# A change to a kernel

A Trainium2 kernel in raw Bass. Each change is traced through the code before it is run; then its result is given, and at the end why.

## The inputs

From the reference program:

~~~python
D_MODEL = 1024
BATCH = 1
SEQ = 256
DEPTH = 2
CHUNK = 64
N_META = 16
D_MIX = D_MODEL
D_POOL = D_MIX // 4
D_CONV = D_MIX // 4
D_RET = D_MIX - D_POOL - D_CONV
POOL_WINDOWS = (2, 4, 8, 16)
N_POOL_GROUPS = len(POOL_WINDOWS)
POOL_GROUP = D_POOL // N_POOL_GROUPS
CONV_WIDTH = 31
RET_HEADS = 4
RET_HEAD_DIM = D_RET // RET_HEADS
ROPE_BASE = 10000.0
D_FF = ((8 * D_MODEL // 3 + 63) // 64) * 64
D_IN = D_POOL + 2 * D_CONV + 4 * D_RET
DEEPNORM_ALPHA = (2.0 * DEPTH) ** 0.25
DEEPNORM_BETA = (8.0 * DEPTH) ** -0.25
LN_EPS = 1e-5
HEAD_DIM = 64
Q_BLOCK = 128
EPS = 1e-6
NEG_INF = -1e30
A_HEADS = 8
A_PATTERNS = ((128, 1), (512, 4), (2048, 16))
B_HEADS = 4
B_DK = 64
B_DV = 128
B_GATE_RANK = 16
B_GATE_TAU = 16.0
B_CHUNK = 64
C_HEADS = 8
C_KV_HEADS = 2
C_WINDOW = 128
D_HEADS = 8
D_Q_RANK = 384
D_KV_RANK = 256
D_NOPE = 64
D_ROPE = 32
D_V = 64
D_FF_2 = -(-8 * D_MODEL // (3 * 256)) * 256
L0_IN = sum(L0_IN_SIZES)
L0_MIX = A_HEADS * HEAD_DIM + B_HEADS * B_DV
def setup_inputs(seed=0):
    out = dict(first_inputs(seed))
    for name, value in second_inputs(seed + 1).items():
        if name != "x":
            out[name + "_2"] = value
    return out
def setup_inputs(seed=0):
    import zlib
    import numpy as np
    out = dict(_drawn_inputs(seed))
    spreads = {}
    factors = {'conv_db': 3.476,
     'conv_ln_b': 6.91,
     'norm_ffn_post_2': 3.329,
     'gla_norm_2': 3.473,
     'mla_q_norm_2': 8.0,
     'mla_kv_norm_2': 7.509}
    for name, (base, spread) in spreads.items():
        noise = np.random.default_rng([zlib.crc32(name.encode()), seed]).standard_normal(out[name].shape)
        drawn = base * np.exp(spread * noise) if base else spread * noise
        out[name] = __import__('jax').numpy.asarray(drawn.astype(out[name].dtype))
    for name, factor in factors.items():
        out[name] = (out[name] * factor).astype(out[name].dtype)
    return out
~~~

## The kernel

This version passes the check below. Parts that the changes do not touch are left out, as marked.

~~~python
from contextlib import ExitStack
import numpy as np
import concourse.bass as bass
from concourse import mybir
F32 = mybir.dt.float32
F32R = mybir.dt.float32r
I32 = mybir.dt.int32
ALU = mybir.AluOpType
ACT = mybir.ActivationFunctionType
AX = mybir.AxisListType
P = 128
D = 1024
KD = D // P
META = 16
SEQ = 256
T = META + SEQ
# ... lines 17 to 20 left out
RMS_EPS = 1e-6
HEADS = 4
TAPS = 31
KTOK = [(0, 128), (128, 128), (256, 16)]
UP_BLOCKS = 2 * KD
DOWN_BLOCKS = FT
SLOT = DOWN_BLOCKS * P
FFN_CHUNKS = FT + KD
# ... lines 29 to 34 stand in the diff
IN_ORDER = [2, 3, 4, 5, 0, 1] + list(range(6, 22))
BRANCH_FFN, BRANCH_MIX = 0.5 / ALPHA, 1.0 / ALPHA
U = T + 2
DEFER_UP, DEFER_IN = 4, 3
LAST_NORM = (LAYERS - 1, 2)
V_LN, V_PSC, V_CDB, V_CG, V_CB, V_GN, V_DW = 0, 48, 50, 52, 54, 56, 60
NV = V_DW + 2 * TAPS
U_ING, U_INB, U_RMS, U_GATEB, U_GLAN, U_QN, U_KVN = 0, 8, 16, 80, 82, 83, 86
NU = 88
class Seen:
    def __init__(self):
        self.n = {}
    def at(self, sem, ahead):
        return self.n.get(sem.name, 0) + ahead
    def skip(self, sem, by):
        self.n[sem.name] = self.n.get(sem.name, 0) + by
    def next(self, sem, by=1):
        self.skip(sem, by)
        return self.at(sem, 0)
# ... lines 54 to 81 left out
def forward(nc, a):
    with ExitStack() as ctx:
# ... lines 84 to 86 left out
        S = SEQ
# ... lines 88 to 116 left out
        wgb = place("wgb", [P, 2 * DEFER_IN, 2])
# ... lines 118 to 120 left out
        acc = place("acc", [P, T])
# ... lines 122 to 128 left out
        inv_count = place("inv_count", [P, 2, T])
# ... lines 130 to 141 left out
        one = placer(region((ghi_at + KD * T4, glo_at), (glo_at + KD * T4, g_end), (late_end, limit)))
        xpad = one("xpad", [P, 2, 16 + T])
        upad = one("upad", [P, 2, TAPS - 1 + T])
        ca = one("ca", [P, 2, T])
        cg = one("cg", [P, 2, T])
        qk_raw = one("qk_raw", [P, 2, T])
        qk_swap = one("qk_swap", [P, 2, T])
        qT = one("qT", [P, HEADS, T])
        kT = one("kT", [P, HEADS, T])
        conv_y = one("conv_y", [P, 2, T])
        conv_t = one("conv_t", [P, 2, T])
# ... lines 153 to 158 stand in the diff
        smalls = placer(region((sq_at, sq_at + KD * T4)))
        sqb = smalls("sqb", [P, 2, T])
        acc2 = smalls("acc2", [P, T])
        m0 = smalls("m0", [P, T])
        mu = smalls("mu", [P, T])
        musq = smalls("musq", [P, T])
        win = [place(f"win{i}", [P, 2, 16 + T], offset=y_at + i * 2 * (16 + T) * 4) for i in range(3)]
# ... lines 166 to 179 left out
        both = placer(both_at)
# ... lines 181 to 217 left out
        def sem(name):
            return ctx.enter_context(nc.semaphore(name))
# ... lines 220 to 230 left out
        consts_loaded = sem("consts_loaded")
# ... lines 232 to 264 left out
        affine = sem("affine")
# ... lines 266 to 270 left out
        z_copied = sem("z_copied")
        rope_ready = sem("rope_ready")
        pool_in = sem("pool_in")
        pool_mixed = sem("pool_mixed")
        small_done = sem("small_done")
        conv_in = sem("conv_in")
        conv_mul = sem("conv_mul")
        conv_sum = sem("conv_sum")
        conv_done = sem("conv_done")
# ... lines 280 to 334 left out
        qd_roped = sem("qd_roped")
        kn_ready = sem("kn_ready")
        kn_copied = sem("kn_copied")
        vd_ready = sem("vd_ready")
        vd_copied = sem("vd_copied")
        kd_ready = sem("kd_ready")
        out_t = sem("out_t")
        out_c = sem("out_c")
# ... lines 343 to 348 stand in the diff
        def us(buf, k, lo=0, n=T):
            return buf[:, k * U + lo:k * U + lo + n]
        def ucol(buf, col):
            return buf[:].rearrange("p (k u) -> p k u", u=U)[:, :, col]
        def half(buf, hd, lo, n):
            return buf[64 * (hd % 2):64 * (hd % 2) + 64, hd // 2, lo:lo + n]
        def both_tiles(row):
            return row[:].rearrange("p (a n) -> p a n", a=1).broadcast_to([P, 2, T])
# ... lines 357 to 366 left out
        VALUES = range(14, 18)
# ... lines 368 to 370 left out
        def _(sp):
# ... lines 372 to 377 left out
            def load(src, blocks, ahead, pairs=0):
                slot = st.slot(ahead)
                sp.wait_ge(w_ready, st.value(ahead, pairs, 1))
                sp.dma_start(raw[:, slot, 0:blocks * P], src).then_inc(loaded[slot], 16)
            def ffn(i):
                for name, n, blocks in (("up_w", FT, UP_BLOCKS), ("down_w", KD, DOWN_BLOCKS)):
                    src = a[name].rearrange("f c p n -> (f c) p n")
                    ahead = 0
                    if i == 0 and name == "up_w":
                        half = UP_BLOCKS // 2 * P
                        sp.dma_start(raw[:, 0, 0:half], src[0, :, 0:half]).then_inc(half_loaded, 16)
                        sp.dma_start(raw[:, 0, half:2 * half], src[0, :, half:2 * half]).then_inc(loaded[0], 16)
                        load(src[1], blocks, 1)
                        ahead = 1
                    with sp.Fori(ahead, n // 2) as c:
                        for j in range(2):
                            load(src[bass.ds(c * 2 + i * n + j, 1)].rearrange("a p n -> (a p) n"), blocks, j, c)
                    st.c += n
            def straight(chunks):
                for i, (src, blocks) in enumerate(chunks):
                    load(src, blocks, i)
                st.c += len(chunks)
            for l in range(LAYERS):
                ffn(l * 2)
                straight([(a["in_w"][l, c, :, 0:n * KD * P], n * KD) for c, n in enumerate(IN_GROUPS)])
                straight([(a["out_w"][l, c], 2 * KD) for c in range(OUT_CHUNKS)])
                ffn(l * 2 + 1)
            straight([(a["even_w"][c, :, 0:n * KD * P], n * KD) for c, n in enumerate(EVEN_GROUPS)])
            straight([(a["out_w"][2, c], 2 * KD) for c in range(OUT_CHUNKS)])
            ffn(4)
            straight([(a["odd_w"][c, :, 0:n * KD * P], n * KD) for c, n in enumerate(ODD_GROUPS)])
# ... lines 409 to 418 left out
        def _(pool):
# ... lines 420 to 423 left out
            for dst, name in ((vec, "vec"), (decay, "decay"), (rope_cos, "rope_cos"),
                              (rope_sin, "rope_sin"), (inv_count, "inv_count"), (sinks, "sinks")):
                pool.dma_start(dst[:], a[name]).then_inc(consts_loaded, 16)
            def add_tiles(ready, source, n):
                for m in range(1, KD - 1):
                    pool.wait_ge(ready, seen.at(ready, m + 1))
                    if m > 1:
                        pool.wait_ge(acc_added, seen.next(acc_added))
                    pool.tensor_tensor(acc[:, 0:n], acc[:, 0:n] if m > 1 else source[:, 0, 0:n], source[:, m, 0:n],
                                       ALU.add).then_inc(acc_added if m < KD - 2 else acc_ready, 1)
                seen.skip(ready, KD)
            def residual_sums(taken):
                pool.wait_ge(affine, seen.next(affine, KD))
                pool.wait_ge(m0_copied, seen.next(m0_copied))
                for k in range(taken, KD):
                    pool.tensor_tensor(h[:, k, :], h[:, k, :], m0[:], ALU.subtract).then_inc(hm_ready, 1)
                for k in range(1, KD):
                    pool.wait_ge(y_ready, seen.at(y_ready, k + 1))
                    if k > 1:
                        pool.wait_ge(acc_added, seen.next(acc_added))
                    pool.tensor_tensor(acc[:], acc[:] if k > 1 else y[:, 0, :], y[:, k, :], ALU.add)\
                        .then_inc(acc_added if k < KD - 1 else acc_ready, 1)
                    pool.wait_ge(squared, seen.at(squared, k + 1))
                    if k > 1:
                        pool.wait_ge(acc2_added, seen.next(acc2_added))
                    pool.tensor_tensor(acc2[:], acc2[:] if k > 1 else sqb[:, 0, :], sqb[:, k % 2, :], ALU.add)\
                        .then_inc(acc2_added if k < KD - 1 else acc2_ready, 1)
                seen.skip(y_ready, KD)
                seen.skip(squared, KD)
            def normalise():
                pool.wait_ge(u_ready, seen.next(u_ready, KD))
                pool.wait_ge(mu_ready, seen.next(mu_ready))
                pairs = [y[:, 2 * j:2 * j + 2, :] for j in range(KD // 2)]
                for p in pairs:
                    pool.tensor_tensor(p, p, both_tiles(mu), ALU.subtract).then_inc(t1_ready, 1)
                pool.wait_ge(rstd_ready, seen.next(rstd_ready))
# ... lines 460 to 485 stand in the diff
                residual_sums(2)
                if l == LAYERS - 1:
                    for dst, name in ((rel_a, "rel_a"), (logc, "logc"), (rel_c, "rel_c"), (mask_d, "mask_d"),
                                      (tril, "tril"), (scan_m, "scan_m"), (gup, "gup"), (rcos, "rcos"),
                                      (rsin, "rsin")):
                        pool.dma_start(dst[:], a[name]).then_inc(tables_loaded, 16)
                normalise()
# ... lines 493 to 504 left out
            for units in (range(UN), range(UN, 3 * UN)):
                seen.skip(squared, KD)
                divide(units)
                add_tiles(squared, sq, S)
                seen.skip(squared, KD)
                add_tiles(squared, sq, S)
        @block.tensor
        def _(pe):
# ... lines 513 to 528 left out
            def output_sum(n):
                pe.wait_ge(acc_ready, seen.next(acc_ready))
                pe.matmul(ps[7][:, 0:n], ones[:], acc[:, 0:n], start=True, stop=False)
                seen.skip(y_ready, KD)
                pe.wait_ge(squared, seen.next(squared, KD))
                pe.matmul(ps[7][:, 0:n], ones[:], sq[:, KD - 1, 0:n], start=False, stop=True).then_inc(var_ready, 1)
            def shift():
                pe.wait_ge(y0_ready, seen.at(y0_ready, 1))
                pe.matmul(ps[6][:, 0:T], ones[:], y[:, 0, :], start=True, stop=True).then_inc(m0_ready, 1)
            def residual_sums():
                pe.wait_ge(acc_ready, seen.next(acc_ready))
                pe.matmul(ps[6][:, 0:T], ones[:], acc[:], start=True, stop=True).then_inc(mean_ready, 1)
                pe.wait_ge(acc2_ready, seen.next(acc2_ready))
                pe.matmul(ps[7][:, 0:T], ones[:], acc2[:], start=True, stop=True).then_inc(var_ready, 1)
                seen.skip(squared, KD)
# ... lines 544 to 561 left out
            def ffn(n=T, shifted=0, prelude=False):
                def up(i, j, c=None):
# ... lines 564 to 568 left out
                    pe.wait_ge(up_free, seen.at(up_free, i * 2 + (j + 1)))
                    if c is not None and c < shifted:
                        for e in range(2):
                            last = shifted_tile(ps[2 * j + e], slot, 2, e, (c, e) == (0, 0))
                    elif c == shifted:
# ... lines 574 to 580 left out
                def down(i, j):
                    slot = st.slot(j)
                    pe.wait_ge(w_ready, chunk_is_split(j, i))
                    if not isinstance(i, int) or i:
                        pe.wait_ge(y_ready, seen.at(y_ready, i * 2 + (j - 1)))
                    if isinstance(i, int) and (i, j) == (0, 0):
                        pe.wait_ge(g_ready, seen.at(g_ready, FT - 2))
                    for k in range(FT):
                        if isinstance(i, int) and (i, j, k) == (0, 0, FT - 2):
                            pe.wait_ge(g_ready, seen.at(g_ready, FT))
# ... lines 591 to 595 left out
                for c in range(shifted + 2):
                    up(c // 2, c % 2, c)
                with pe.Fori(shifted // 2 + 1, FT // 2) as i:
# ... lines 599 to 601 left out
                seen.skip(up_free, FT)
# ... lines 603 to 608 left out
                seen.skip(g_ready, FT)
                if n == T:
                    seen.skip(y_ready, KD)
                    seen.skip(y0_ready, 1)
# ... lines 613 to 624 left out
            def project_out(n=T):
                for c in range(1, OUT_CHUNKS):
                    pe.wait_ge(w_ready, chunk_is_split(c))
                    for e in range(2):
                        if n == T and c == 1:
                            pe.wait_ge(y0_ready, seen.at(y0_ready, e + 1))
                        else:
                            pe.wait_ge(y_ready, seen.at(y_ready, 2 * c + e - 1))
# ... lines 633 to 644 left out
            def in_tiles(sizes, order, by_token, tokens, banks, copied, n, between, shifted=0):
                z = 0
                def bank_is_free(z):
                    if z >= banks:
                        pe.wait_ge(copied, seen.at(copied, z - banks + 1))
# ... lines 650 to 702 left out
            for l in range(LAYERS):
# ... lines 704 to 706 left out
                pe.wait_ge(pool_in, seen.next(pool_in))
# ... lines 708 to 710 left out
                pe.wait_ge(conv_done, seen.next(conv_done, 2))
# ... lines 712 to 720 left out
                def scores(hd):
                    for t, (lo, m) in enumerate(KTOK):
                        n = 3 * hd + t
                        if n >= 4:
                            pe.wait_ge(ret_p, seen.at(ret_p, n - 3))
                        pe.matmul(ps[n % 4][0:m, 0:T], kT[:, hd, lo:lo + m], qT[:, hd, :],
                                  start=True, stop=True).then_inc(ret_s, 1)
                def values(hd):
                    if hd >= 2:
                        pe.wait_ge(ret_oc, seen.at(ret_oc, hd - 1))
                    for t, (lo, m) in enumerate(KTOK):
                        pe.wait_ge(ret_p, seen.at(ret_p, 3 * hd + t + 1))
# ... lines 733 to 735 left out
                def mean(hd):
                    if hd == 0:
                        pe.wait_ge(small_done, seen.next(small_done, 2))
                    else:
                        pe.wait_ge(ret_cent, seen.at(ret_cent, hd))
                    pe.wait_ge(ret_oc, seen.at(ret_oc, hd + 1))
                    pe.matmul(ps[6][:, 0:T], ones[:], o_c[:, hd, :], start=True, stop=True).then_inc(ret_mean, 1)
                def variance(hd):
                    if hd:
                        pe.wait_ge(ret_std, seen.at(ret_std, hd))
                    pe.wait_ge(ret_sqd, seen.at(ret_sqd, hd + 1))
# ... lines 747 to 945 left out
        def _(act):
# ... lines 947 to 954 left out
            def vcol(l, col):
                return vec[:, l, col:col + 1]
# ... lines 957 to 965 left out
            def shifted_tile(l, i, k):
# ... lines 967 to 975 left out
                if k >= 2:
                    act.wait_ge(acc2_added, seen.at(acc2_added, max(1, k - 2)))
# ... lines 978 to 985 left out
            def normed_tile(l, i, k):
# ... lines 987 to 990 left out
                act.activation(h[:, k, :], y[:, k, :], ACT.Identity, scale=gain, bias=bias).then_inc(affine, 1)
            def pre_norm(ready):
                squares(xk, ready, S)
                deviation(S)
                for k in range(KD):
                    act.wait_ge(normed, seen.next(normed))
                    act.activation(hs(h_hi, k, 0, S), y[:, k, 0:S], ACT.Copy).then_inc(affine, 1)
# ... lines 998 to 1001 left out
            def square_tile(m):
                act.wait_ge(y_ready, seen.at(y_ready, m + 1))
                f = bass.ds(m, 1)
                act.activation(sq[:, f, 0:S], y[:, f, 0:S], ACT.Square).then_inc(squared, 1)
            def ffn(after, n=T, l=None, i=None, norm=None):
                def silu(j, i, c):
                    act.wait_ge(chunk_used, st.value(j, i, 2))
                    if norm is not None and c in (DEFER_UP, DEFER_UP + 1):
                        act.wait_ge(g_hi_done, seen.at(g_hi_done, c - 1))
                    act.activation(sig[:, j, 0:n], ps[2 * j][:, 0:n], ACT.Silu).then_inc(silu_ready, 1)
                def deferred_silu(c):
                    act.wait_ge(q_ready, seen.next(q_ready))
                    if c >= 2:
                        act.wait_ge(g_hi_done, seen.at(g_hi_done, c - 1))
# ... lines 1016 to 1043 left out
                seen.skip(g_hi_done, FT)
# ... lines 1045 to 1051 left out
                else:
# ... lines 1053 to 1057 left out
                    seen.skip(y_ready, KD)
# ... lines 1059 to 1063 left out
            def in_tiles(sizes, order, by_token, banks, after, copy, before=lambda c: None, shifted=0):
                z = sum(sizes[:shifted])
                for c, tiles in enumerate(sizes):
                    if c < shifted:
                        continue
                    if c != shifted:
                        split_next(sizes[c + 1] * KD if c + 1 < len(sizes) else after, 0, c + 1)
                    before(c)
                    if order[z] in by_token:
                        tile_is_ready(c, 1, 2)
                        copy(order[z], ps[z % banks])
                        copy(order[z + 1], ps[(z + 1) % banks])
                        z += 2
                        continue
                    for e in range(tiles):
                        tile_is_ready(c, e, tiles)
                        copy(order[z], ps[z % banks])
                        z += 1
                st.c += len(sizes)
            def mix_split(k, n):
                act.activation(g_hi[:, k, 0:n], y[:, k, 0:n], ACT.Copy, scale=BRANCH_MIX if n == T else 1.0)\
                    .then_inc(mix_hi, 1)
            def project_out(n=T, l=None):
                for c in range(OUT_CHUNKS):
# ... lines 1088 to 1092 left out
                    elif c:
                        shifted_tile(l, 1, 2 * c - 2)
                        shifted_tile(l, 1, 2 * c - 1)
                seen.skip(tile_ready, OUT_CHUNKS)
                st.c += OUT_CHUNKS
                if n < T:
                    seen.skip(y_ready, KD)
# ... lines 1100 to 1103 left out
            for t, (_, m) in enumerate(KTOK):
# ... lines 1105 to 1107 left out
            for t in (0, 2):
                m = KTOK[t][1]
                act.wait_ge(xscale_ready, t + 1)
                act.activation(x_tok[0:m, t, :], x_tok[0:m, t, :], ACT.Identity, scale=xstat[0:m, t, 15:16],
                               bias=xstat[0:m, t, 16:17]).then_inc(xn_ready[t], 1)
            act.wait_ge(uvec_loaded, 16)
            for k in range(KD):
# ... lines 1115 to 1121 left out
                act.activation(hs(h_hi, k), ps[2 + k % 6][:, 0:T], ACT.Identity, scale=gain, bias=bias)
                act.activation(h[:, k, :], ps[2 + k % 6][:, 0:T], ACT.Identity, scale=gain, bias=bias)\
                    .then_inc(affine, 1)
            split_next(UP_BLOCKS, 0, 1)
            act.wait_ge(consts_loaded, 16 * 6)
            for l in range(LAYERS):
                ffn(IN_GROUPS[0] * KD, T, l, 0, (l - 1, 2) if l else None)
                split_next(IN_GROUPS[1] * KD, 0, 1)
                residual_deviation()
                def copy(z, bank):
                    if z < 2:
                        last = act.activation(xpad[:, z, 16:16 + T], bank[:, 0:T], ACT.Copy)
                    elif z < 4:
                        last = act.activation(ca[:, z - 2, :], bank[:, 0:T], ACT.Copy)
                    elif z < 6:
                        last = act.activation(cg[:, z - 4, :], bank[:, 0:T], ACT.Sigmoid)
                    elif z in QK:
                        i = z - QK[0]
                        if i >= 2:
                            act.wait_ge(rope_ready, seen.at(rope_ready, i - 1))
# ... lines 1142 to 1144 left out
                    elif z in VALUES:
                        i = (z - VALUES[0]) // 2 * 2
# ... lines 1147 to 1154 left out
                    last.then_inc(z_copied, 1)
                def deferred_copy(c):
                    act.wait_ge(q_ready, seen.next(q_ready))
                    dst, fn = ((ca, ACT.Identity), (cg, ACT.Sigmoid), (xpad, ACT.Identity))[c]
                    for e in range(2):
                        out = dst[:, e, 16:16 + T] if dst is xpad else dst[:, e, :]
                        act.activation(out, q_in[:, c % 2, e, :], fn, bias=wgb[:, 2 * c + e, 1:2])\
                            .then_inc(z_copied, 1)
                split_next(2 * KD, 0, 2)
                deferred_copy(0)
                split_next(2 * KD, 0, 3)
                deferred_copy(1)
                for k in range(5):
                    normed_tile(l, 0, k)
                split_next(2 * KD, 0, 4)
                for k in range(5, KD):
# ... lines 1171 to 1177 stand in the diff
                    act.activation(y[:, j, :], ps[j][:, 0:T], ACT.Identity, scale=vcol(l, V_PSC + j))\
                        .then_inc(small_done, 1)
                for j in range(2):
                    act.wait_ge(conv_cent, seen.next(conv_cent))
                    act.activation(conv_sq[:, j, :], conv_y[:, j, :], ACT.Square).then_inc(conv_sqd, 1)
                act.wait_ge(conv_var, seen.next(conv_var))
                act.activation(std[:], ps[7][:, 0:T], ACT.Sqrt, scale=1.0 / (2 * P), bias=eps[:, 0:1])\
                    .then_inc(conv_std, 1)
                for j in range(2):
                    act.wait_ge(conv_nrm, seen.next(conv_nrm))
                    act.activation(conv_y[:, j, :], conv_y[:, j, :], ACT.Silu, scale=vcol(l, V_CG + j),
                                   bias=vcol(l, V_CB + j)).then_inc(conv_act, 1)
# ... lines 1190 to 1196 left out
                for i in range(HEADS + 2):
                    if i < HEADS:
                        act.wait_ge(ret_cent, seen.at(ret_cent, i + 1))
                        act.activation(o_sq[:, i % 2, :], o_c[:, i, :], ACT.Square).then_inc(ret_sqd, 1)
                    if 0 <= i - 1 < HEADS:
                        hd = i - 1
                        act.wait_ge(ret_var, seen.next(ret_var))
                        act.activation(o_std[:, hd % 2, :], ps[7][:, 0:T], ACT.Sqrt, scale=1.0 / P,
# ... lines 1205 to 1208 left out
                seen.skip(ret_cent, HEADS)
# ... lines 1210 to 1215 left out
            for k in range(KD):
                act.wait_ge(normed, seen.next(normed))
                act.activation(xk(k), y[:, k, META:T], ACT.Identity, bias=vcol(LAYERS - 1, V_LN + 40 + k))\
# ... lines 1219 to 1246 left out
            def copy(z, bank):
                if z < 4:
                    last = act.activation(qa[:, z, :], bank[:, 0:S], ACT.Copy, scale=EIGHTH)
                elif z < 8:
                    last = act.activation(ka[:, z - 4, :], bank[:, 0:S], ACT.Copy)
                elif z in EVEN_TOKEN:
                    dst, i = (va, z - 8) if z < 12 else (vb, z - 16)
                    if z % 2:
                        return
                    act.activation(dst[:, :, i * P:(i + 2) * P],
                                   bank[:, :].rearrange("p (t n) -> p t n", t=2), ACT.Copy).then_inc(z2_copied, 2)
                    return
                elif z < 14:
                    last = act.activation(qb[:, z - 12, :], bank[:, 0:S], ACT.Copy, scale=EIGHTH)
                elif z < 16:
                    last = act.activation(kb[:, z - 14, :], bank[:, 0:S], ACT.Copy)
                elif z < 24:
# ... lines 1264 to 1267 left out
            def before(c):
                if 2 <= c < UN + 5:
                    attention(c - 2, UN, UN, 0, lambda u: 1, lambda u: 0)
                if c == 5:
# ... lines 1272 to 1277 left out
                    act.activation(zb[:], zb[:], ACT.Exp, scale=-1.0).then_inc(act_seq, 1)
                    act.wait_ge(act_seq, 2)
                    act.activation(zb[:], zb[:], ACT.Ln, bias=1.0).then_inc(gate_log, 1)
                if c == 8:
                    act.wait_ge(gate_cum, 1)
                    act.activation(za[:], dmid[:], ACT.Exp)
                    act.activation(zb[:], dmid[:], ACT.Exp, scale=-1.0)
                    act.activation(qhat[:], bc[:], ACT.Exp)
                    act.activation(khat[:], dlast[:], ACT.Exp).then_inc(gate_exp, 1)
            in_tiles(EVEN_GROUPS, EVEN_ORDER, EVEN_TOKEN, 3, 2 * KD, copy, before)
# ... lines 1288 to 1293 left out
            for hd in range(6):
# ... lines 1295 to 1297 left out
                if 1 <= hd < 5:
                    act.wait_ge(gla_var, hd)
                    act.activation(g_std[:, hd - 1, :], ps[hd - 1][:, 0:S], ACT.Sqrt, scale=1.0 / P,
# ... lines 1301 to 1311 left out
            def copy(z, bank):
# ... lines 1313 to 1403 left out
        def _(dve):
            seen, st = Seen(), Stream()
            def link(ins):
                ins.then_inc(dve_seq, 1)
                dve.wait_ge(dve_seq, seen.next(dve_seq))
            def split_next(blocks, pairs=0, ahead=1):
                if blocks:
                    slot = st.slot(ahead)
                    dve.wait_ge(w_hi_done, st.value(ahead, pairs, 1))
                    dve.tensor_tensor(w_lo[:, slot, 0:blocks * P], raw[:, slot, 0:blocks * P],
                                      w_hi[:, slot, 0:blocks * P].bitcast(F32), ALU.subtract).then_inc(w_ready, 1)
            def vcol(l, col):
                return vec[:, l, col:col + 1]
# ... lines 1417 to 1426 left out
            def take_tile(k, bank, taken):
                if k < taken:
                    dve.tensor_tensor(y[:, k, :], h[:, k, :], bank[:, 0:T], ALU.add).then_inc(y0_ready, 1)
                else:
                    dve.wait_ge(hm_ready, seen.next(hm_ready))
                    dve.tensor_tensor(y[:, k, :], h[:, k, :], bank[:, 0:T], ALU.add).then_inc(y_ready, 1)
            def shifted_tile(l, i, k):
# ... lines 1434 to 1443 left out
                dve.scalar_tensor_tensor(us(u_lo, k, 0, T), y[:, k, :], vcol(l, gain + k),
                                         us(u_hi, k, 0, T).bitcast(F32), ALU.mult, ALU.subtract).then_inc(u_ready, 1)
# ... lines 1446 to 1456 left out
            def deferred_norm(c, q, w, banks, free):
# ... lines 1458 to 1464 left out
                if free:
                    last.then_inc(up_free, 1)
                    dve.wait_ge(up_free, seen.at(up_free, c + 1))
# ... lines 1468 to 1470 left out
            def low_tile(k):
                dve.wait_ge(affine, seen.next(affine))
# ... lines 1473 to 1477 left out
            def pre_norm(col):
                inverse_std(S)
                for k in range(KD + 1):
                    if k < KD:
                        scaled(k, xk(k), col)
                    if k:
                        dve.wait_ge(affine, seen.next(affine))
                        dve.tensor_tensor(hs(h_lo, k - 1, 0, S), y[:, k - 1, 0:S],
                                          hs(h_hi, k - 1, 0, S).bitcast(F32), ALU.subtract).then_inc(h_ready, 1)
                seen.skip(normed, KD)
            def post_norm(col, early):
                split_next(early)
                inverse_std(S)
                for k in range(KD + 1):
                    if k < KD:
                        scaled(k, y[:, k, 0:S], col)
                    if k:
                        dve.wait_ge(normed, seen.next(normed))
                        dve.tensor_tensor(xk(k - 1), xk(k - 1), y[:, k - 1, 0:S], ALU.add).then_inc(x_ready, 1)
            def copy_tile(m, bank):
                dve.tensor_copy(y[:, m, 0:S].rearrange("p a n -> p (a n)"), bank[:, 0:S]).then_inc(y_ready, 1)
            def ffn(after, n=T, l=None, i=None, deferred=False):
                def up(i, j, last):
# ... lines 1501 to 1507 left out
                    dve.wait_ge(silu_ready, seen.at(silu_ready, i * 2 + (j + 1)))
                    dve.scalar_tensor_tensor(gf[:, j, 0:n], sig[:, j, 0:n], BRANCH_FFN if n == T else 1.0,
                                             ps[2 * j + 1][:, 0:n], ALU.mult, ALU.mult).then_inc(up_free, 1)
                    dve.wait_ge(up_free, seen.at(up_free, i * 2 + (j + 1)))
# ... lines 1512 to 1514 left out
                    dve.wait_ge(g_hi_done, seen.at(g_hi_done, i * 2 + (j + 1)))
                    dve.tensor_tensor(g_lo[:, f, 0:n].rearrange("p a n -> p (a n)"), gf[:, j, 0:n],
                                      hi.bitcast(F32), ALU.subtract).then_inc(g_ready, 1)
                def take(c):
                    deferred_norm(c, q_ffn[:, c % 2], 2 * (c % 2), ps[2 * (c % 2):2 * (c % 2) + 2], True)
                def gated(c):
                    j = c % 2
                    dve.wait_ge(silu_ready, seen.at(silu_ready, c + 1))
                    dve.wait_ge(q_ready, seen.next(q_ready))
                    link(dve.scalar_tensor_tensor(gf[:, j, :], q_ffn[:, j, 1, :], wgb[:, 2 * j + 1, 1:2],
                                                  sig[:, j, :], ALU.add, ALU.mult))
                    dve.tensor_scalar(g_hi[:, c, :], gf[:, j, :], BRANCH_FFN, None, ALU.mult).then_inc(g_hi_done, 1)
                    dve.wait_ge(g_hi_done, seen.at(g_hi_done, c + 1))
                    dve.scalar_tensor_tensor(g_lo[:, c, :], gf[:, j, :], BRANCH_FFN, g_hi[:, c, :].bitcast(F32),
                                             ALU.mult, ALU.subtract).then_inc(g_ready, 1)
# ... lines 1530 to 1555 left out
                for s in (silu_ready, up_free, g_hi_done):
                    seen.skip(s, FT)
# ... lines 1558 to 1593 left out
            def mix_split(tiles, n):
                for k in tiles:
                    dve.wait_ge(mix_hi, seen.next(mix_hi))
                    dve.scalar_tensor_tensor(g_lo[:, k, 0:n], y[:, k, 0:n], BRANCH_MIX if n == T else 1.0,
                                             g_hi[:, k, 0:n].bitcast(F32), ALU.mult, ALU.subtract)\
# ... lines 1599 to 1603 left out
            seen.skip(up_free, 2)
            for t, (_, m) in enumerate(KTOK):
# ... lines 1606 to 1608 left out
                link(last)
                dve.bn_aggr(xstat[0:m, t, 12:14], xstat[0:m, t, 0:12]).then_inc(xvar_ready, 1)
            for t, (_, m) in enumerate(KTOK):
                dve.wait_ge(xstd_ready, t + 1)
                link(dve.reciprocal(xstat[0:m, t, 15:16], xstat[0:m, t, 14:15]))
                dve.scalar_tensor_tensor(xstat[0:m, t, 16:17], xstat[0:m, t, 12:13], -1.0, xstat[0:m, t, 15:16],
                                         ALU.mult, ALU.mult).then_inc(xscale_ready, 1)
                if t == 1:
                    dve.wait_ge(xscale_ready, 2)
                    dve.tensor_scalar(x_tok[:, 1, :], x_tok[:, 1, :], xstat[:, 1, 15:16], xstat[:, 1, 16:17],
                                      ALU.mult, ALU.add).then_inc(xn_ready[1], 1)
            for k in range(KD):
                if k in (0, 2):
                    lo, hi = k * UP_BLOCKS // 4 * P, (k + 2) * UP_BLOCKS // 4 * P
                    dve.wait_ge(half_hi if k == 0 else w_hi_done, 1)
                    dve.tensor_tensor(w_lo[:, 0, lo:hi], raw[:, 0, lo:hi], w_hi[:, 0, lo:hi].bitcast(F32),
                                      ALU.subtract).then_inc(half_ready if k == 0 else w_ready, 1)
                low_tile(k)
            split_next(UP_BLOCKS, 0, 1)
            dve.wait_ge(consts_loaded, 16 * 6)
            for l in range(LAYERS):
                ffn(IN_GROUPS[0] * KD, T, l, 0, l > 0)
                split_next(IN_GROUPS[1] * KD, 0, 1)
# ... lines 1632 to 1660 stand in the diff
                    link(dve.tensor_tensor(qk_swap[:, i % 2, :], qk_swap[:, i % 2, :], rope_sin[:], ALU.mult))
                    dve.tensor_tensor(dst, qk_raw[:, i % 2, :], qk_swap[:, i % 2, :], ALU.add)\
                        .then_inc(rope_ready, 1)
                def take(c):
                    z = 2 * c
                    deferred_norm(c, q_in[:, c % 2], 2 * c, [ps[(z + e) % 4] for e in range(2)], False)
                take(0)
                split_next(2 * KD, 0, 2)
                take(1)
                split_next(2 * KD, 0, 3)
                dve.tensor_copy(taps[:, 0:TAPS], vec[:, l, V_DW + TAPS:V_DW + 2 * TAPS])
                dve.tensor_copy(taps[:, TAPS:TAPS + 1], vcol(l, V_CDB + 1))
                dve.wait_ge(z_copied, seen.at(z_copied, 4))
                dve.tensor_tensor(upad[:, :, TAPS - 1:], ca[:], cg[:], ALU.mult).then_inc(conv_in, 1)
                for k in range(5):
                    low_tile(k)
                take(2)
                split_next(2 * KD, 0, 4)
                for k in range(5, KD):
# ... lines 1680 to 1687 stand in the diff
                        continue
                    if c > DEFER_IN:
                        split_next(IN_GROUPS[c + 1] * KD if c + 1 < len(IN_GROUPS) else 2 * KD, 0, c + 1)
                    if c < 7:
                        dve.wait_ge(z_copied, seen.at(z_copied, z + tiles))
                        rope(z - QK[0])
                        rope(z + 1 - QK[0])
# ... lines 1695 to 1698 left out
                while tap < TAPS:
                    conv_tap(tap)
                    tap += 1
                seen.skip(z_copied, 22)
                seen.skip(tile_ready, 8)
                st.c += len(IN_GROUPS)
                dve.wait_ge(conv_mean, seen.next(conv_mean))
                for j in range(2):
                    dve.scalar_tensor_tensor(conv_y[:, j, :], ps[6][:, 0:T], -1.0 / (2 * P), conv_y[:, j, :],
                                             ALU.mult, ALU.add).then_inc(conv_cent, 1)
                dve.wait_ge(conv_std, seen.next(conv_std))
                link(dve.reciprocal(rstd[:], std[:]))
                for j in range(2):
                    dve.tensor_tensor(conv_y[:, j, :], conv_y[:, j, :], rstd[:], ALU.mult).then_inc(conv_nrm, 1)
                for i in range(HEADS + 4):
                    if i < HEADS:
                        for t, (lo, m) in enumerate(KTOK):
# ... lines 1716 to 1723 left out
                    if 0 <= i - 2 < HEADS:
                        hd = i - 2
                        dve.wait_ge(ret_mean, seen.next(ret_mean))
                        dve.scalar_tensor_tensor(o_c[:, hd, :], ps[6][:, 0:T], -1.0 / P, o_c[:, hd, :],
                                                 ALU.mult, ALU.add).then_inc(ret_cent, 1)
                        dve.wait_ge(ret_cent, seen.next(ret_cent))
                        link(dve.scalar_tensor_tensor(y[:, 4 + hd, :], o_c[:, hd, :], vcol(l, V_GN + hd),
                                                      gate_s[:, hd, :], ALU.mult, ALU.mult))
                    if 0 <= i - 3 < HEADS:
                        hd = i - 3
                        dve.wait_ge(ret_std, seen.next(ret_std))
                        link(dve.reciprocal(o_rstd[:, hd, :], o_std[:, hd % 2, :]))
# ... lines 1736 to 1752 left out
            dve.scalar_tensor_tensor(musq[:], ps[7][:, 0:T], 1.0 / D, musq[:], ALU.mult, ALU.subtract)\
                .then_inc(var_done, 1)
            dve.wait_ge(mu_ready, seen.next(mu_ready))
            for k in range(KD):
                last = dve.tensor_tensor(y[:, k, META:T], y[:, k, META:T], mu[:, META:T], ALU.subtract)
            link(last)
            inverse_std(T)
            for k in range(KD):
                dve.scalar_tensor_tensor(y[:, k, META:T], y[:, k, META:T], vcol(LAYERS - 1, V_LN + 32 + k),
                                         rstd[:, META:T], ALU.mult, ALU.mult).then_inc(normed, 1)
            seen.skip(normed, KD)
            def logits(u, low, add_bias):
# ... lines 1765 to 1772 left out
                link(add_bias(unit_banks(u, start), b, t, j, keys))
# ... lines 1774 to 1778 left out
            def sloped(rel):
                def add(banks, b, t, j, keys):
                    for e in range(2):
                        last = dve.scalar_tensor_tensor(att_s[:, b, e, 1:1 + keys], rel[:, t, 0:keys],
                                                        2.0 ** -(2 * j + e + 1), banks[e][:, 0:keys],
                                                        ALU.mult, ALU.add)
                    return last
                return add
            def dilated(banks, b, t, j, keys):
                link(sloped(rel_a)(banks, b, t, j, keys))
                for e in range(2):
                    last = dve.tensor_tensor(att_s[:, b, e, 1:1 + keys], att_s[:, b, e, 1:1 + keys],
                                             logc[:, t, 0:keys], ALU.add)
                return last
            def causal(banks, b, t, j, keys):
                for e in range(2):
                    last = dve.tensor_tensor(att_s[:, b, e, 1:1 + keys], banks[e][:, 0:keys],
                                             mask_d[:, t, 0:keys], ALU.add)
# ... lines 1797 to 1812 left out
            def then(c):
                if c == 6:
                    dve.wait_ge(gate_log, 1)
                    for j in range(2):
                        last = dve.tensor_scalar(za[:, j, :], ps[3][:, j * S:(j + 1) * S],
                                                 uvec[:, U_GATEB + j:U_GATEB + j + 1], 0.0, ALU.add, ALU.min)
# ... lines 1819 to 1890 left out
            def then(c):
# ... lines 1892 to 1905 left out
                elif c == 5:
                    for k in range(5):
                        dve.wait_ge(c_hi, k + 1)
                        dve.tensor_tensor(g_lo[:, k, 0:S], cqkv[:, k, :], g_hi[:, k, 0:S].bitcast(F32),
                                          ALU.subtract).then_inc(c_ready, 1)
# ... lines 1911 to 1948 left out
    seen = chunk[:, None] <= chunk[None, :]
# ... lines 1950 to 2085 left out
~~~

## The check

Each version is built for the chip and then run in the instruction-level simulator with its race detector on. The run must end, and the outputs must be finite and agree with the reference within bounds. A version can fail by a data race, a semaphore race, a deadlock, NaN or inf, wrong values, a read of memory that it has not written, or a refusal by the build. The simulator fills memory that was never written with NaN and refuses most reads of bytes that still belong to an earlier tile.

## Change 1, to the kernel above

~~~diff
--- before.py
+++ after.py
@@ -29,6 +29,8 @@
 IN_GROUPS = [2] * 10 + [1] * 2
 OUT_CHUNKS = KD // 2
 EVEN_GROUPS = [2] * 12 + [1]
+CONV_N = [0, 0, 0, 0, 0, 5, 5, 4, 4, 4, 4, 4]
+CONV_AT = [range(1 + sum(CONV_N[:c]), 1 + sum(CONV_N[:c + 1])) for c in range(len(IN_GROUPS))]
 ODD_GROUPS = [2] * 6
 EVEN_ORDER = [0, 4, 8, 9, 1, 5, 24, 12, 2, 6, 10, 11, 3, 7, 13, 14, 15, 20, 16, 17, 18, 19, 21, 22, 23]
 ODD_ORDER = [6, 7, 8, 9, 10, 11, 4, 5, 0, 1, 2, 3]
@@ -153,6 +155,7 @@
         taps = one("taps", [P, TAPS + 1])
         conv_sq = one("conv_sq", [P, 2, T])
         o_sq = conv_sq
+        conv_ring = [conv_t[:, 0, :], conv_t[:, 1, :], conv_sq[:, 0, :], conv_sq[:, 1, :]]
         pool_y = one("pool_y", [P, 2, T])
         q_ffn = place("q_ffn", [P, 2, 2, T], offset=ghi_at + 16 * T4)
         q_in = place("q_in", [P, 2, 2, T], offset=sig_at)
@@ -343,6 +346,7 @@
         stored = sem("stored")
         dve_seq = sem("dve_seq")
         act_seq = sem("act_seq")
+        pool_seq = sem("pool_seq")
         block = ctx.enter_context(nc.Block())
         def hs(buf, k, lo=0, n=T):
             return buf[:, k * T + lo:k * T + lo + n]
@@ -460,26 +464,38 @@
                 for p in pairs:
                     pool.wait_ge(t1_ready, seen.next(t1_ready))
                     pool.tensor_tensor(p, p, both_tiles(rstd), ALU.mult).then_inc(t_ready, 1)
+            def link(ins):
+                ins.then_inc(pool_seq, 1)
+                pool.wait_ge(pool_seq, seen.next(pool_seq))
+            def pool_windows():
+                pool.wait_ge(z_copied, seen.at(z_copied, 6))
+                pool.wait_ge(affine, seen.at(affine, KD))
+                W = 16 + T
+                src = xpad
+                for i, w in enumerate((1, 2, 4, 8)):
+                    dst = win[i % 3]
+                    link(pool.tensor_tensor(dst[:, :, 2 * w - 1:W], src[:, :, 2 * w - 1:W],
+                                            src[:, :, w - 1:W - w], ALU.add))
+                    r, j = 64 * (i % 2), i // 2
+                    link(pool.tensor_tensor(pool_y[r:r + 64, j, :], dst[r:r + 64, j, 16:W],
+                                            inv_count[r:r + 64, j, :], ALU.mult))
+                    src = dst
+                pool.tensor_tensor(pool_y[:], pool_y[:], xpad[:, :, 16:W], ALU.subtract).then_inc(pool_in, 1)
+                seen.skip(z_copied, 22)
+            pool.wait_ge(consts_loaded, 16 * 6)
             for l in range(LAYERS):
                 residual_sums(1)
                 normalise()
                 pool.dma_start(mixw[:], a["mixw"][l])\
                     .then_inc(mixw_loaded, 16)
                 pool.wait_ge(conv_in, seen.next(conv_in))
-                def product(i):
-                    if i >= 3:
-                        pool.wait_ge(conv_sum, seen.at(conv_sum, i - 1))
-                    pool.tensor_scalar(conv_t[:, i % 2, :], upad[:, 1, i:i + T], taps[:, i:i + 1], 0.0,
-                                       ALU.mult, ALU.add).then_inc(conv_mul, 1)
                 pool.tensor_scalar(conv_y[:, 1, :], upad[:, 1, 0:T], taps[:, 0:1], taps[:, TAPS:TAPS + 1],
                                    ALU.mult, ALU.add).then_inc(conv_sum, 1)
-                product(1)
+                pool_windows()
                 for i in range(1, TAPS):
-                    if i + 1 < TAPS:
-                        product(i + 1)
                     pool.wait_ge(conv_mul, seen.at(conv_mul, i))
                     pool.wait_ge(conv_sum, seen.at(conv_sum, i))
-                    pool.tensor_tensor(conv_y[:, 1, :], conv_y[:, 1, :], conv_t[:, i % 2, :], ALU.add)\
+                    pool.tensor_tensor(conv_y[:, 1, :], conv_y[:, 1, :], conv_ring[i % 4], ALU.add)\
                         .then_inc(conv_done if i == TAPS - 1 else conv_sum, 1)
                 seen.skip(conv_mul, TAPS - 1)
                 seen.skip(conv_sum, TAPS - 1)
@@ -1171,7 +1187,16 @@
                     normed_tile(l, 0, k)
                 deferred_copy(2)
                 seen.skip(tile_ready, 3)
-                in_tiles(IN_GROUPS, IN_ORDER, VALUES, 4, 2 * KD, copy, shifted=DEFER_IN)
+                def products(c):
+                    if c == 5:
+                        act.wait_ge(conv_in, seen.next(conv_in))
+                    for i in CONV_AT[c]:
+                        if i >= 5:
+                            act.wait_ge(conv_sum, seen.at(conv_sum, i - 3))
+                        act.activation(conv_ring[i % 4], upad[:, 1, i:i + T], ACT.Identity, scale=taps[:, i:i + 1])\
+                            .then_inc(conv_mul, 1)
+                in_tiles(IN_GROUPS, IN_ORDER, VALUES, 4, 2 * KD, copy, products, DEFER_IN)
+                seen.skip(conv_sum, TAPS - 1)
                 seen.skip(rope_ready, 2 * HEADS)
                 for j in range(2):
                     act.wait_ge(pool_mixed, seen.next(pool_mixed))
@@ -1632,29 +1657,20 @@
                 residual_deviation()
                 dve.memset(xpad[:, :, 0:16], 0.0)
                 link(dve.memset(upad[:, :, 0:TAPS - 1], 0.0))
-                def pool_windows():
-                    W = 16 + T
-                    src = xpad
-                    for i, w in enumerate((1, 2, 4, 8)):
-                        dst = win[i % 3]
-                        link(dve.tensor_tensor(dst[:, :, 2 * w - 1:W], src[:, :, 2 * w - 1:W],
-                                               src[:, :, w - 1:W - w], ALU.add))
-                        r, j = 64 * (i % 2), i // 2
-                        last = dve.tensor_tensor(pool_y[r:r + 64, j, :], dst[r:r + 64, j, 16:W],
-                                                 inv_count[r:r + 64, j, :], ALU.mult)
-                        src = dst
-                    link(last)
-                    dve.tensor_tensor(pool_y[:], pool_y[:], xpad[:, :, 16:W], ALU.subtract).then_inc(pool_in, 1)
                 def conv_tap(i):
                     u, w = upad[:, 0, i:i + T], vcol(l, V_DW + i)
+                    out = acc[:] if i % 2 else conv_y[:, 0, :]
                     if i == 0:
-                        ins = dve.tensor_scalar(conv_y[:, 0, :], u, w, vcol(l, V_CDB), ALU.mult, ALU.add)
+                        ins = dve.tensor_scalar(out, u, w, vcol(l, V_CDB), ALU.mult, ALU.add)
+                    elif i == 1:
+                        ins = dve.tensor_scalar(out, u, w, None, ALU.mult)
                     else:
-                        ins = dve.scalar_tensor_tensor(conv_y[:, 0, :], u, w, conv_y[:, 0, :], ALU.mult, ALU.add)
+                        ins = dve.scalar_tensor_tensor(out, u, w, out, ALU.mult, ALU.add)
+                    ins.then_inc(dve_seq, 1)
+                    seen.skip(dve_seq, 1)
+                    dve.wait_ge(dve_seq, seen.at(dve_seq, 0 if i == TAPS - 1 else -1))
                     if i == TAPS - 1:
-                        ins.then_inc(conv_done, 1)
-                    else:
-                        link(ins)
+                        dve.tensor_tensor(conv_y[:, 0, :], conv_y[:, 0, :], acc[:], ALU.add).then_inc(conv_done, 1)
                 def rope(i):
                     dst = (qT if i < HEADS else kT)[:, i % HEADS, :]
                     dve.tensor_tensor(qk_raw[:, i % 2, :], qk_raw[:, i % 2, :], rope_cos[:], ALU.mult)
@@ -1680,8 +1696,6 @@
                     low_tile(k)
                 dve.wait_ge(conv_in, seen.next(conv_in))
                 seen.skip(q_ready, DEFER_IN)
-                dve.wait_ge(z_copied, seen.at(z_copied, 6))
-                pool_windows()
                 z, tap = 6, 0
                 for c, tiles in enumerate(IN_GROUPS):
                     if c < DEFER_IN:
~~~

### Trace

1. The diff, hunk by hunk.
 - Constants: `CONV_N` and `CONV_AT` assign product indices to in-projection groups.
 - Buffers: `conv_ring` names four [P, T] slices, two of `conv_t` and two of `conv_sq`. No new space.
 - Semaphore: `pool_seq`.
 - Pool: its own `link` and `pool_windows`; a wait for `consts_loaded`; the products are removed; sums read `conv_ring[i % 4]`. Touches `xpad`, `win` (over `y`), `pool_y`, `inv_count`, `z_copied`, `affine`, `pool_in`.
 - Activation: `products(c)` passed as `before`; waits `conv_in`, `conv_sum`, increments `conv_mul`.
 - Vector: windows removed; `conv_tap` alternates `conv_y[:, 0, :]` and `acc`, with a lagging `dve_seq` wait and a final add.
 - Vector: the wait for `z_copied` 6 and the windows call go.

2. Index table. `IN_GROUPS` has 12 entries, as does `CONV_N`, and the latter sums to 5+5+4*5 = 30. `CONV_AT[5]` is 1..5, `[6]` 6..10, `[7]` 11..14, `[8]` 15..18, `[9]` 19..22, `[10]` 23..26, `[11]` 27..30. That is every tap 1..30 once. `in_tiles` skips c < 3 and calls `before(c)` for 3..11; groups 3 and 4 are empty. The positional arguments match `sizes, order, by_token, banks, after, copy, before, shifted`. Complete.

3. Ring reuse. Does product i overwrite a slice whose sum has not finished? Pool's tap 0 raises `conv_sum` to 1 and sum k raises it to k+1. Product i reuses the slice of i-4, so it needs `conv_sum` >= i-3, exactly `seen.at(conv_sum, i - 3)`. i=5: slot 1, waits 2, sum 1 done. i=17: slot 1, waits 14, sum 13 done. i=30: slot 2, waits 27, sum 26 done. i=1..4 take fresh slices. In the other direction, `pool.wait_ge(conv_mul, seen.at(conv_mul, i))` covers product i. Per layer `conv_sum` gains 1+29 = 30 (tap 30 goes to `conv_done`), and both skips are `TAPS - 1` = 30. Counts agree in layer 1 too.

4. Is `conv_sq` free this early? It comes from the same placer `one` as `conv_y`, `xpad` and `upad`, so it is disjoint from them. The ACT queue reaches c=5 after `deferred_copy(2)` and waits for `conv_in`, so the FFN that used the g area is over. In the previous layer its readers as `o_sq` precede `project_out`. Later this layer the square waits for `conv_cent`, behind `conv_mean`, behind PE's `conv_done` wait for 2. Closed on these waits.

5. What do the products read? `upad` and `taps` come from the Vector engine. Both `taps` copies and the linked `upad` memset precede the multiply carrying `.then_inc(conv_in, 1)`; the Trainium skill page on PSUM describes the Vector queue as strict FIFO, and ACT waits for that increment at c=5. `upad` is 30+T wide and i+T tops out at 30+T. Scale as a [P, 1] pointer is a form the ScalarE page allows. The product uses fp32 and no bias. Legal.

6. Pool windows, inputs. `inv_count` is loaded by DMA; the new wait for 96 covers all six loads at their full count. `xpad[:, :, 16:]` is written by `deferred_copy(2)`, whose increments are the fifth and sixth of `z_copied`; the wait is 6 and the later skip 22, equal to 20+2 tiles. In layer 1 the target is 28. `xpad[:, :, 0:16]` is memset by Vector ahead of the linked `upad` memset, before `conv_in`, which Pool has already awaited.

7. Pool windows, arithmetic. W=288 if T=272. w=1 writes columns 1..287 of win[0]; w=2 reads from 1 and writes from 3 in win[1]; w=4 reads from 3, writes from 7 in win[2]; w=8 reads from 7, writes from 15 in win[0]. The multiply reads 16..287. No unwritten column. The GPSIMD page warns that consecutive Pool instructions do not order the Q7 cores; here each window and multiply is linked and completion awaited, including the last before the subtraction. Halves start at the same partition (0 or 64) in all operands.

8. `win` covers `y` tiles 0 to 6. Are readers of `y` finished? The old Vector code ran after all eight `low_tile` waits on `affine`. Pool waits `seen.at(affine, KD)`: in layer 0 it has consumed 8 in `residual_sums(1)`, so the target is 16, the eight `normed_tile` increments after reading `y`. The u tiles read `y` and are covered by `u_ready` in `normalise`. Does `low_tile` read `y`? Part of its body is left out, but it is also used at the start, where only `h` and `h_hi` have been written from PSUM, so its source cannot be `y`. The next `residual_sums` consumes the same 8 with `next`. Counts consistent.

9. Who writes `y` after the windows? Activation writes `y[:, j, :]` after `pool_mixed`, which follows PE's `pool_in`. Vector writes `y[:, 4 + hd, :]`, formerly ordered by its own `link` waits. Now it waits `ret_mean`; PE's `mean(0)` waits `small_done`, which follows `pool_mixed` and `pool_in`. The chain holds.

10. Deadlock? Pool issues tap 0, then needs `z_copied` 6 and `affine`; both are issued by ACT before `in_tiles`. ACT at c=5 issues products 1..4, then waits for sum 1, which needs only product 1 and the windows. At c=6, product 10 waits for sum 6; products up to 9 are issued. At c=11, product 30 waits for sum 26. Pool waits on nothing from later groups. `conv_in` is issued by Vector before `take(2)` and needs only the first four copies. No cycle.

11. Vector taps. After tap i the count is n and the wait is n-1, so tap i-1 is complete before tap i+1 issues, and i+1 shares its accumulator with i-1. Tap 1 initialises `acc` without reading it. Rope links between taps wait for the whole count, which only strengthens this. After tap 30, `at(dve_seq, 0)` completes both 29 and 30 before the final add. This lag closes each tap's same-engine read of its accumulator. `conv_done` still gets two increments, one from each engine.

12. Lifetime of `acc`. Earlier it holds the sum PE reads into `ps[6]`. Its result leads through `mu_ready`, normalisation, `affine` and `low_tile`, before any tap. Next writer: Pool in `residual_sums(2)`, after `y_ready` of the output projection, which follows PE's `conv_done` wait. Splitting the sum into even and odd taps and adding them changes only fp32 rounding.

13. The removed Vector wait for `z_copied` 6: what else leaned on it? `take(2)` reuses `q_in[:, 0]`, covered by the remaining wait for 4. Taps read `upad` only, and rope waits for its own `z + tiles`. Nothing printed is left uncovered.

14. Weighing. No fault emerged. The riskiest new access is Pool's write of `win` over `y`, closed by `pool.wait_ge(affine, seen.at(affine, KD))`; next is the ring write, closed by `seen.at(conv_sum, i - 3)`. Residual doubt lies in left-out lines such as the placement of `acc` and the body of `low_tile`. The forecast is a pass.

Verdict before the run: it passes the check (chance of passing: 87 in 100).

### Result

The version passed the check. It also gave the right result on a Trainium2 chip.

## Why change 1 passed

A near version failed with a data race:

~~~text
RaceCondition: Serialization hazard (Pool instruction with Q7 core 0 reading SBUF partitions 64-79 then Pool instruction with Q7 core 4 reading SBUF partitions 64-79): the earlier instruction is Pool instruction #47 and engine Pool is only synchronized with Pool instructions through #46 when the current instruction issues; two Q7 cores both reading, or both writing, the same 16 SBUF partitions at the same time can corrupt data and hang the Pool engine (seen on trn2 hardware). Make the Pool engine wait for the earlier instruction's completion before it issues the current one.
Earlier instruction:
[cut]
~~~

From that version to this one:

~~~diff
--- before.py
+++ after.py
@@ -478,8 +478,7 @@
                                             src[:, :, w - 1:W - w], ALU.add))
                     r, j = 64 * (i % 2), i // 2
-                    last = pool.tensor_tensor(pool_y[r:r + 64, j, :], dst[r:r + 64, j, 16:W],
-                                              inv_count[r:r + 64, j, :], ALU.mult)
+                    link(pool.tensor_tensor(pool_y[r:r + 64, j, :], dst[r:r + 64, j, 16:W],
+                                            inv_count[r:r + 64, j, :], ALU.mult))
                     src = dst
-                link(last)
                 pool.tensor_tensor(pool_y[:], pool_y[:], xpad[:, :, 16:W], ALU.subtract).then_inc(pool_in, 1)
                 seen.skip(z_copied, 22)
~~~

The windows now run on Pool, where operands start at different partitions. The rule comes from the message, and from the settled fact that Q7 cores are counted from the operand's start partition.

The multiply at `r, j = 64 * (i % 2), i // 2` starts at partition 64 for i = 1 and 3, so core 0 reads 64-79. A full-height window add starts at 0, so core 4 reads 64-79. In the near version the multiply was only assigned to `last`. The message's pair, core 0 then core 4 with Pool synchronized one instruction short (#46 before #47), is likely the i = 1 multiply followed by the i = 2 window add. Its only order was queue order. The i = 3 multiply was already closed by `link(last)`.

In the passing version `link(pool.tensor_tensor(pool_y[r:r + 64, j, :], ...` waits on `pool_seq` after every multiply, so each change of start partition is crossed with Pool's earlier work complete. Before the change the block ran on Vector, where this core rule does not arise. The chip run also gave the right result.

The trace in hindsight. Step 7 decided it: "each window and multiply is linked and completion awaited" names the protecting lines. It cited only the warning about reading another core's writes, not the start-partition mapping that makes two reads collide, and step 14 ranked other accesses as riskier.

Step 10 is false in "Pool waits on nothing from later groups": its `conv_mul` waits for 6 to 30 need products issued at c = 6 to 11. No cycle follows from them, since the only Pool sum that product i waits for is sum i-4 (from i = 5 on). Step 13 is false in "Taps read `upad` only": they also read `vec` and, from tap 2, `out`.

Step 8 on `low_tile` and step 12 on where `acc` lies rested on left-out lines; the pass supports both on the simulator.

To carry over. When elementwise work with half-height operands moves to Pool, count Q7 cores from each operand's start partition, and check that a completion wait separates an instruction starting at 64 from a neighbour starting at 0 that touches the same partitions, even if both only read them.
